# A change to a kernel

A Trainium2 kernel in Tile. Each change is traced through the code before it is run; then its result is given, and at the end why.

## The inputs

From the reference program:

~~~python
D_MODEL = 2048
BATCH = 1
SEQ = 256
DEPTH = 1
S5_WIDTH = D_MODEL // 2
S5_GROUP = 16
S5_GROUPS = S5_WIDTH // S5_GROUP
S5_STATE = 64
DT_MIN = 1e-3
DT_MAX = 1e-1
S5_MAX_RE = -1e-4
HGRN_WIDTH = D_MODEL // 2
HGRN_EXPAND = 128
HGRN_HEADS = HGRN_WIDTH // HGRN_EXPAND
HGRN_HEAD_DIM = HGRN_EXPAND
HGRN_CHUNK = 64
D_FF = 5632
CONV_WIDTH = 3
RMS_EPS = 1e-6
N_IN = S5_WIDTH + 4 * HGRN_WIDTH + 2 * D_MODEL
kernel_name = 'hybrid_s5_hgrn2_gated_merge_block'
_first_inputs = setup_inputs
_narrow_inputs = setup_inputs
~~~

The reference program's inputs, by name, type and shape:

~~~text
x: float32 [1, 256, 2048]
ln_mix_g: float32 [1, 2048]
w_in: float32 [1, 2048, 9216]
s5_a_re: float32 [1, 64, 64]
s5_a_im: float32 [1, 64, 64]
s5_log_dt: float32 [1, 64]
s5_b_re: float32 [1, 64, 64, 16]
s5_b_im: float32 [1, 64, 64, 16]
s5_c_re: float32 [1, 64, 16, 64]
s5_c_im: float32 [1, 64, 16, 64]
s5_d: float32 [1, 64, 16]
s5_w_glu: float32 [1, 1024, 1024]
s5_b_glu: float32 [1, 1024]
w_proj_s5: float32 [1, 1024, 2048]
hgrn_lb_logits: float32 [2, 1024]
hgrn_norm_g: float32 [1, 1024]
w_proj_hgrn: float32 [1, 1024, 2048]
w_out: float32 [1, 2048, 2048]
ln_ffn_g: float32 [1, 2048]
w_up: float32 [1, 2048, 11264]
conv_w: float32 [1, 3, 11264]
conv_b: float32 [1, 11264]
w_down: float32 [1, 5632, 2048]
ln_final_g: float32 [2048]
~~~

## The kernel

This version passes the check below. Parts that the changes do not touch are left out, as marked.

~~~python
import math
from contextlib import ExitStack
import numpy as np
import concourse.bass as bass
import concourse.tile as tile
from concourse import mybir
from concourse._compat import with_exitstack
F32 = mybir.dt.float32
F32R = mybir.dt.float32r
I32 = mybir.dt.int32
U8 = mybir.dt.uint8
AF = mybir.ActivationFunctionType
ALU = mybir.AluOpType
P = 128
D = 2048
T = 256
NKC = D // P
WID = 1024
NF = 5632
EPS = 1e-6
S5_MAX_RE = -1e-4
TWO_PI = float(np.nextafter(np.float32(2 * math.pi), np.float32(0)))
HALF_PI = float(np.float32(math.pi / 2))
ROUND = 12582912.0
ROUND12 = 3072.0
C_ID, C_IOTA, C_IOTA16, C_GG, C_CM = 0, 128, 144, 160, 162
C_N = 166
LEVELS = (1, 2, 4, 8, 16, 32, 64)
# ... lines 29 to 44 left out
def _inv_two_pi():
    parts, rest = [], 1.0 / (2.0 * math.pi)
    for _ in range(3):
        e = math.floor(math.log2(rest))
        q = 2.0 ** (e - 11)
        v = math.floor(rest / q) * q
        parts.append(v)
        rest -= v
    return parts
# ... lines 54 to 61 left out
):
    nc = tc.nc
    V, A, G, S, PE = nc.vector, nc.scalar, nc.gpsimd, nc.sync, nc.tensor
    LA = 2
    LOAD_AHEAD = 6
    CREDIT = 1.4
    cst = ctx.enter_context(tc.tile_pool(name="cst", bufs=1))
    wp = ctx.enter_context(tc.tile_pool(name="wp", bufs=1))
    up = ctx.enter_context(tc.tile_pool(name="up", bufs=1))
    tp = ctx.enter_context(tc.tile_pool(name="tp", bufs=1))
    psm = ctx.enter_context(tc.tile_pool(name="psm", bufs=2, space=bass.MemoryType.PSUM))
    psb = ctx.enter_context(tc.tile_pool(name="psb", bufs=1, space=bass.MemoryType.PSUM))
    psx = ctx.enter_context(tc.tile_pool(name="psx", bufs=2, space=bass.MemoryType.PSUM))
    dram = ctx.enter_context(tc.tile_pool(name="dram", bufs=1, space=bass.MemoryType.DRAM))
    N_UNITS = 26
    uid = [0]
    def unit(dt=F32):
        uid[0] += 1
        return up.tile([P, 1024], dt, tag="u4", name=f"u{uid[0]}", bufs=N_UNITS)
    def tmp(dt=F32):
        uid[0] += 1
        return tp.tile([P, 512], dt, tag="tmp", name=f"t{uid[0]}", bufs=6)
    def reload_tile():
        uid[0] += 1
        return tp.tile([P, 512], F32, tag="rl", name=f"rl{uid[0]}", bufs=2)
    def scratch():
        uid[0] += 1
        return dram.tile([P, 512], F32, name=f"d{uid[0]}")
    def axbank():
        uid[0] += 1
        return psx.tile([P, 512], F32, tag="ax", name=f"ax{uid[0]}")
    def v3(t, n):
        return t.rearrange("p (a b) -> p a b", a=n)
    class Chunks:
        def __init__(self, n, dt=F32):
            self.units = [unit(dt) for _ in range(n // 4)]
        def at(self, k, n=1):
            return self.units[k // 4][:, (k % 4) * T:(k % 4 + n) * T]
    cf = cst.tile([P, C_N], F32, name="cf")
    S.dma_start(out=cf, in_=cst_f)
    ident = cf[:, C_ID:C_ID + P]
    x_tok = [[unit() for _ in range(2)] for _ in range(2)]
# ... lines 104 to 111 left out
    packA, packB = pack[0:104, 0:P], pack[0:64, P:2 * P]
    packC = [pack[0:P if i < 2 else 96, (2 + i) * P:(3 + i) * P] for i in range(3)]
    def rows(ap):
        return ap.rearrange("o (r c) -> (o r) c", c=P)
    A.dma_start(out=packA[0:16, :], in_=rows(ln_mix_g))
    A.dma_start(out=packA[16:32, :], in_=rows(lb_logits))
    G.dma_start(out=packA[32:40, :], in_=s5_d.rearrange("o (r g) c -> (o r) (g c)", g=8))
    G.dma_start(out=packA[40:48, :], in_=rows(b_glu))
    G.dma_start(out=packA[48:56, :], in_=rows(norm_g))
    A.dma_start(out=packA[56:72, :], in_=rows(ln_ffn_g))
    A.dma_start(out=packA[72:104, :], in_=a_re.rearrange("o (q g) p -> (o q) (g p)", g=2))
    A.dma_start(out=packB[0:32, :], in_=a_im.rearrange("o (q g) p -> (o q) (g p)", g=2))
    ldt = pack[0:64, 5 * P:5 * P + 2]
    G.dma_start(out=ldt[32:64, :], in_=log_dt.rearrange("o (q g) -> (o q) g", g=2))
    cw_rows = conv_w.rearrange("o j (r c) -> (o j r) c", c=P)
    G.dma_start(out=packC[0], in_=cw_rows[0:128, :])
    G.dma_start(out=packC[1], in_=cw_rows[128:256, :])
    G.dma_start(out=packC[2][0:8, :], in_=cw_rows[256:264, :])
    G.dma_start(out=packC[2][8:96, :], in_=rows(conv_b))
    masks = cst.tile([P, len(LEVELS), P], U8, name="masks")
    mraw = unit()
    G.dma_start(out=v3(mraw[:, 0:len(LEVELS) * P], len(LEVELS)), in_=cst_m)
    G.tensor_copy(masks, v3(mraw[:, 0:len(LEVELS) * P], len(LEVELS)))
    ones = cst.tile([P, P], F32, name="ones")
    G.memset(ones, 1.0)
    epsc = cst.tile([P, 1], F32, name="epsc")
    G.memset(epsc, EPS)
    halfpi = cst.tile([P, 1], F32, name="halfpi")
    G.memset(halfpi, HALF_PI)
    colA = cst.tile([P, 104], F32, name="colA")
    colB = cst.tile([P, 64], F32, name="colB")
    colC = cst.tile([P, 352], F32, name="colC")
    g_mix = colA[:, 0:16]
    d_col = colA[:, 32:40]
    bglu_col = colA[:, 40:48]
    ng_col = colA[:, 48:56]
    g_ffn = colA[:, 56:72]
    lb_col = cst.tile([P, 8], F32, name="lb_col")
    oml_col = cst.tile([P, 8], F32, name="oml_col")
    def conv_col(j, n):
        return colC[:, j * 88 + n:j * 88 + n + 1]
# ... lines 153 to 155 left out
    jobs = [0]
    def weight_step(src, mm, need=None, extra_load=None):
        st = Step()
        st.src, st.mm, st.need, st.extra_load = src, mm, need, extra_load
        st.after = None
        steps.append(st)
        return st
    def load_step(st):
        uid[0] += 1
        st.w = wp.tile([P, 1024], F32, tag="wr", name=f"wr{uid[0]}", bufs=4)
        S.dma_start(out=v3(st.w, st.src.shape[1]), in_=st.src)
    def split_step(st):
        uid[0] += 1
        st.wh = wp.tile([P, 1024], F32R, tag="wh", name=f"wh{uid[0]}", bufs=LA + 1)
        st.wl = wp.tile([P, 1024], F32R, tag="wl", name=f"wl{uid[0]}", bufs=LA + 1)
        A.copy(st.wh, st.w)
        V.tensor_tensor(out=st.wl, in0=st.w, in1=st.wh.bitcast(F32), op=ALU.subtract)
    def split_pair(hi, lo, src):
        A.copy(hi, src)
        V.tensor_tensor(out=lo, in0=src, in1=hi.bitcast(F32), op=ALU.subtract)
    def new_job():
        jobs[0] += 1
        return jobs[0]
    def mm_bank():
        uid[0] += 1
        return psm.tile([P, 2, 512], F32, tag="mm", name=f"mm{uid[0]}")
    def fm_job(wap, c0, nkc, xs, epi, need=None, extra_load=None):
        job = new_job()
        box = {}
        ng = nkc // 4
        for g in range(ng):
            def mm(st, g=g):
                if g == 0:
                    box["ps"] = mm_bank()
                ps = box["ps"]
                wh, wl = v3(st.wh, 4), v3(st.wl, 4)
                for j in range(2):
                    for k in range(4):
                        kc = 4 * g + k
                        xh, xl = xs(kc)
                        cols = slice(j * P, (j + 1) * P)
                        first, last = kc == 0, kc == nkc - 1
                        PE.matmul(ps[:, j, :T], wh[:, k, cols], xh, start=first, stop=False)
                        PE.matmul(ps[:, j, :T], wh[:, k, cols], xl, start=False, stop=False)
                        PE.matmul(ps[:, j, :T], wl[:, k, cols], xh, start=False, stop=last)
            src = wap[0, g * 512:(g + 1) * 512, c0:c0 + 256].rearrange("(k p) c -> p k c", p=P)
            st = weight_step(src, mm, need(g) if need else None, extra_load if g == 0 else None)
        st.after = (job, lambda: epi(box["ps"]))
        return job
    def tm_job(wap, c0, width, nkc, kper, xs, epi, need=None, extra_load=None):
        job = new_job()
        box = {}
        ng = nkc // kper
        for g in range(ng):
            def mm(st, g=g):
                if g == 0:
                    box["ps"] = mm_bank()
                ps = box["ps"]
                wh, wl = v3(st.wh, kper), v3(st.wl, kper)
                for k in range(kper):
                    kc = kper * g + k
                    xh, xl = xs(kc)
                    first, last = kc == 0, kc == nkc - 1
                    for j in range(2):
                        tok = slice(j * P, (j + 1) * P)
                        o = ps[:, j, :width]
                        PE.matmul(o, xh[:, tok], wh[:, k, :], start=first, stop=False)
                        PE.matmul(o, xl[:, tok], wh[:, k, :], start=False, stop=False)
                        PE.matmul(o, xh[:, tok], wl[:, k, :], start=False, stop=last)
            src = wap[0, g * kper * P:(g + 1) * kper * P, c0:c0 + width].rearrange("(k p) c -> p k c", p=P)
            st = weight_step(src, mm, need(g) if need else None, extra_load if g == 0 else None)
        st.after = (job, lambda: epi(box["ps"]))
        return job
    def rstd_of(dst, ssum, n, scale):
        v = cst.tile([P, n], F32, tag=f"rs_v{n}", name=f"rsv{uid[0]}")
        s = cst.tile([P, n], F32, tag=f"rs_s{n}", name=f"rss{uid[0]}")
        uid[0] += 1
        A.activation(out=s, in_=ssum, func=AF.Sqrt, bias=epsc, scale=scale)
        V.tensor_scalar(out=v, in0=ssum, scalar1=scale, scalar2=EPS, op0=ALU.mult, op1=ALU.add)
        V.reciprocal(out=dst, in_=s)
        V.tensor_tensor(out=s, in0=dst, in1=dst, op=ALU.mult)
        V.tensor_tensor(out=s, in0=s, in1=v, op=ALU.mult)
        V.tensor_scalar(out=s, in0=s, scalar1=-0.5, scalar2=1.5, op0=ALU.mult, op1=ALU.add)
        V.tensor_tensor(out=dst, in0=dst, in1=s, op=ALU.mult)
    def broadcast_rows(dst, r):
        ax = axbank()
        for j in range(2):
            dg = tp.tile([P, P], F32, tag="dg", name=f"dg{uid[0]}", bufs=2)
            uid[0] += 1
            V.tensor_scalar(out=dg, in0=ident, scalar1=r[:, j:j + 1], scalar2=None, op0=ALU.mult)
            PE.matmul(ax[:, j * P:(j + 1) * P], ones, dg, start=True, stop=True)
        V.tensor_copy(dst, ax[:, :T])
    hT_h = wp.tile([P, NKC, T], F32R, tag="actH", name="hT_h")
    hT_l = wp.tile([P, NKC, T], F32R, tag="actL", name="hT_l")
    R_bc = cst.tile([P, T], F32, name="R_bc")
    xT_dram = [scratch() for _ in range(8)]
    def x_phase():
        ss = cst.tile([P, 2, 4], F32, name="ss_x")
        for c in range(2):
            for j in range(2):
                for h in range(2):
                    junk = tmp()
                    A.activation(out=junk, in_=x_tok[j][c][:, h * 512:(h + 1) * 512], func=AF.Square,
                                 accum_out=ss[:, j, 2 * c + h:2 * c + h + 1])
        ssum = cst.tile([P, 2], F32, name="ssum_x")
        V.tensor_reduce(out=ssum, in_=ss, axis=mybir.AxisListType.X, op=ALU.add)
        r = cst.tile([P, 2], F32, name="r_x")
        rstd_of(r, ssum, 2, 1.0 / D)
        broadcast_rows(R_bc, r)
        ax = axbank()
        PE.transpose(ax[:, 0:104], packA, ident[:104, :104])
        V.tensor_copy(colA, ax[:, 0:104])
        for kp in range(8):
            ax = axbank()
            for a in range(2):
                kc = 2 * kp + a
                for j in range(2):
                    PE.transpose(ax[:, a * T + j * P:a * T + (j + 1) * P],
                                 x_tok[j][kc // 8][:, (kc % 8) * P:(kc % 8 + 1) * P], ident)
            xt = tmp()
            A.copy(xt, ax)
            A.dma_start(out=xT_dram[kp], in_=xt)
            h32 = tmp()
            for a in range(2):
                kc = 2 * kp + a
                V.scalar_tensor_tensor(out=h32[:, a * T:(a + 1) * T], in0=ax[:, a * T:(a + 1) * T],
                                       scalar=g_mix[:, kc:kc + 1], in1=R_bc, op0=ALU.mult, op1=ALU.mult)
            split_pair(hT_h[:, 2 * kp:2 * kp + 2, :], hT_l[:, 2 * kp:2 * kp + 2, :], v3(h32, 2))
    def xs_h(kc):
        return hT_h[:, kc, :], hT_l[:, kc, :]
    u_t = Chunks(8)
    act = {}
    def ensure(name, n=8):
        if name not in act:
            act[name] = Chunks(n)
        return act[name]
    def epi_u(p):
        def epi(ps):
            A.copy(v3(u_t.at(2 * p, 2), 2), ps[:, :, :T])
        return epi
    def epi_q(p):
        def epi(ps):
            A.activation(out=v3(ensure("q").at(2 * p, 2), 2), in_=ps[:, :, :T], func=AF.Silu)
        return epi
    def epi_f(p):
        def epi(ps):
            f, k = ensure("f"), ensure("k")
            t1, t2 = tmp(), tmp()
            A.activation(out=v3(t1, 2), in_=ps[:, :, :T], func=AF.Sigmoid)
            A.activation(out=v3(t2, 2), in_=ps[:, :, :T], func=AF.Sigmoid, scale=-1.0)
            for a in range(2):
                n = 2 * p + a
                A.activation(out=f.at(n), in_=t1[:, a * T:(a + 1) * T], func=AF.Identity,
                             scale=oml_col[:, n:n + 1], bias=lb_col[:, n:n + 1])
                A.activation(out=k.at(n), in_=t2[:, a * T:(a + 1) * T], func=AF.Copy, scale=oml_col[:, n:n + 1])
        return epi
    def epi_spill(dst, func):
        def epi(ps):
            t = tmp()
            A.activation(out=v3(t, 2), in_=ps[:, :, :T], func=func)
            A.dma_start(out=dst, in_=t)
        return epi
    def epi_v(p):
        def epi(ps):
            if "v" not in act:
                act["v"] = [unit(), unit()]
            for j in range(2):
                A.copy(act["v"][j][:, p * 256:(p + 1) * 256], ps[:, j, :256])
        return epi
    g_dram = [scratch() for _ in range(4)]
    gs_dram = [scratch() for _ in range(8)]
    gh_dram = [scratch() for _ in range(8)]
    for p in range(4):
        fm_job(w_in, 0 + 256 * p, 16, xs_h, epi_u(p))
    for p in range(4):
        fm_job(w_in, 1024 + 256 * p, 16, xs_h, epi_q(p))
    for p in range(4):
        fm_job(w_in, 4096 + 256 * p, 16, xs_h, epi_spill(g_dram[p], AF.Silu))
    for p in range(4):
        fm_job(w_in, 2048 + 256 * p, 16, xs_h, epi_f(p))
    for p in range(8):
        fm_job(w_in, 5120 + 256 * p, 16, xs_h, epi_spill(gs_dram[p], AF.Sigmoid))
    for p in range(4):
        tm_job(w_in, 3072 + 256 * p, 256, 16, 4, xs_h, epi_v(p))
    for p in range(8):
        fm_job(w_in, 7168 + 256 * p, 16, xs_h, epi_spill(gh_dram[p], AF.Sigmoid))
    def sp_tiles():
        store = unit()
        n = [0]
        def new(dt=F32):
            i = n[0]
            n[0] += 1
            assert i < 32
            t = store[:, i * 32:(i + 1) * 32]
            return t if dt == F32 else t.bitcast(dt)
        return new
    def exp_parts(new, xin):
        w = xin.shape[1]
        def nw(dt=F32):
            return new(dt)[:, 0:w]
        xc, n, t, r, e, si = nw(), nw(), nw(), nw(), nw(), nw(I32)
        V.tensor_scalar(out=xc, in0=xin, scalar1=-88.0, scalar2=88.3, op0=ALU.max, op1=ALU.min)
        V.tensor_scalar(out=n, in0=xc, scalar1=1.4426950408889634, scalar2=ROUND, op0=ALU.mult, op1=ALU.add)
        V.tensor_scalar(out=n, in0=n, scalar1=-ROUND, scalar2=None, op0=ALU.add)
        V.scalar_tensor_tensor(out=r, in0=n, scalar=-0.693359375, in1=xc, op0=ALU.mult, op1=ALU.add)
        V.scalar_tensor_tensor(out=r, in0=n, scalar=2.12194440e-4, in1=r, op0=ALU.mult, op1=ALU.add)
        V.tensor_scalar(out=t, in0=r, scalar1=1.9875691500e-4, scalar2=1.3981999507e-3, op0=ALU.mult, op1=ALU.add)
# ... lines 363 to 365 left out
        V.tensor_tensor(out=t, in0=t, in1=r, op=ALU.mult)
        V.tensor_tensor(out=t, in0=t, in1=r, op=ALU.mult)
        V.tensor_tensor(out=e, in0=t, in1=r, op=ALU.add)
        V.tensor_scalar(out=si, in0=n, scalar1=127.0, scalar2=8388608.0, op0=ALU.add, op1=ALU.mult)
        return e, si.bitcast(F32)
    def side_s5():
        V.tensor_copy(packB[32:64, :].rearrange("q (g p) -> q g p", g=2),
                      ldt[32:64, :].unsqueeze(2).to_broadcast([32, 2, 64]))
        ax = axbank()
        PE.transpose(ax[:, 0:64], packB, ident[:64, :64])
        V.tensor_copy(colB, ax[:, 0:64])
        ax = axbank()
# ... lines 378 to 385 left out
        V.tensor_tensor(out=m, in0=l0, in1=l1, op=ALU.max)
        z = new()[:, 0:16]
        V.tensor_tensor(out=z[:, 0:8], in0=l0, in1=m, op=ALU.subtract)
        V.tensor_tensor(out=z[:, 8:16], in0=l1, in1=m, op=ALU.subtract)
        e, s = exp_parts(new, z)
        V.scalar_tensor_tensor(out=z, in0=e, scalar=1.0, in1=s, op0=ALU.add, op1=ALU.mult)
        V.tensor_tensor(out=e0, in0=z[:, 0:8], in1=z[:, 8:16], op=ALU.add)
        V.reciprocal(out=e1, in_=e0)
        V.tensor_tensor(out=lb_col, in0=z[:, 0:8], in1=e1, op=ALU.mult)
        V.tensor_scalar(out=oml_col, in0=lb_col, scalar1=-1.0, scalar2=1.0, op0=ALU.mult, op1=ALU.add)
# ... lines 396 to 399 left out
        V.tensor_scalar(out=lam_re, in0=colA[:, 72:104], scalar1=S5_MAX_RE, scalar2=None, op0=ALU.min)
        e, s = exp_parts(new, colB[:, 32:64])
        V.scalar_tensor_tensor(out=dt_, in0=e, scalar=1.0, in1=s, op0=ALU.add, op1=ALU.mult)
        V.tensor_tensor(out=la, in0=lam_re, in1=dt_, op=ALU.mult)
        V.tensor_tensor(out=th, in0=lam_im, in1=dt_, op=ALU.mult)
        yield 2.5
        e, s = exp_parts(new, la)
        mag_c = cst.tile([P, 32], F32, name="mag")
        V.scalar_tensor_tensor(out=mag_c, in0=e, scalar=1.0, in1=s, op0=ALU.add, op1=ALU.mult)
        V.tensor_tensor(out=em1, in0=e, in1=s, op=ALU.mult)
        V.scalar_tensor_tensor(out=em1, in0=s, scalar=-1.0, in1=em1, op0=ALU.add, op1=ALU.add)
# ... lines 411 to 413 left out
        t1, thh, thl, hi, lo, ph, pr = (new2() for _ in range(7))
        V.tensor_scalar(out=t1, in0=th, scalar1=4097.0, scalar2=None, op0=ALU.mult)
        V.tensor_tensor(out=thh, in0=t1, in1=th, op=ALU.subtract)
        V.tensor_tensor(out=thh, in0=t1, in1=thh, op=ALU.subtract)
        V.tensor_tensor(out=thl, in0=th, in1=thh, op=ALU.subtract)
        for i, (src, c) in enumerate(((thh, c1), (thh, c2), (thl, c1))):
# ... lines 420 to 430 left out
        V.scalar_tensor_tensor(out=lo, in0=thl, scalar=c2, in1=lo, op0=ALU.mult, op1=ALU.add)
        V.scalar_tensor_tensor(out=lo, in0=th, scalar=c3, in1=lo, op0=ALU.mult, op1=ALU.add)
        V.tensor_scalar(out=pr, in0=hi, scalar1=ROUND, scalar2=ROUND, op0=ALU.add, op1=ALU.subtract)
        V.tensor_tensor(out=hi, in0=hi, in1=pr, op=ALU.subtract)
        yield 2.5
        V.tensor_tensor(out=ph, in0=hi, in1=lo, op=ALU.add)
        V.tensor_scalar(out=pr, in0=ph, scalar1=-0.5, scalar2=0.5, op0=ALU.max, op1=ALU.min)
        sn, sh, cm1, nr, ni, den, cr, ci = (new2() for _ in range(8))
        A.activation(out=sn, in_=pr, func=AF.Sin, scale=TWO_PI)
        A.activation(out=sh, in_=pr, func=AF.Sin, scale=TWO_PI / 2)
        V.tensor_tensor(out=sh, in0=sh, in1=sh, op=ALU.mult)
        V.tensor_scalar(out=cm1, in0=sh, scalar1=-2.0, scalar2=None, op0=ALU.mult)
# ... lines 443 to 458 left out
        AB = unit()
# ... lines 460 to 473 left out
        BB = unit()
# ... lines 475 to 486 left out
        CT = {}
        for nm, src, col in (("r", c_re, C_CM), ("i", c_im, C_CM + 2)):
# ... lines 489 to 491 left out
            X = unit()
# ... lines 493 to 500 left out
            for half in range(2):
# ... lines 502 to 505 left out
                sl = slice(half * 512, half * 512 + 512)
                A.copy(CT[nm][:, sl], ax)
                if nm == "r":
                    A.mul(CT["nr"][:, sl], ax, -1.0)
            yield 0.2
        zmat = [tp.tile([P, 640], F32, tag="zu", name=f"zmat{i}", bufs=3) for i in range(2)]
        for i in range(2):
            G.memset(zmat[i], 0.0)
        def tables(ct):
            w, r = unit(), unit()
            q0 = 4 * ct
            w4 = w.rearrange("p (q i j) -> p q i j", q=4, i=16)
            V.tensor_tensor(out=w4, in0=tabA[:, q0:q0 + 4, :].unsqueeze(3).to_broadcast([P, 4, 16, 16]),
                            in1=tabB[:, q0:q0 + 4, :].unsqueeze(2).to_broadcast([P, 4, 16, 16]), op=ALU.add)
            V.tensor_scalar(out=r, in0=w, scalar1=ROUND, scalar2=ROUND, op0=ALU.add, op1=ALU.subtract)
            V.tensor_tensor(out=w, in0=w, in1=r, op=ALU.subtract)
            sn, cs = unit(), unit()
            A.activation(out=r, in_=w, func=AF.Abs)
            A.activation(out=sn, in_=w, func=AF.Sin, scale=TWO_PI)
            A.activation(out=cs, in_=r, func=AF.Sin, scale=-TWO_PI, bias=halfpi)
            return sn, cs
        def b_place(ct):
            for i, bb in enumerate((bb_r, bb_i)):
                zv = v3(zmat[i], 4)
                for h in range(2):
                    V.tensor_scalar(out=zv[:, :, 16 * h:16 * h + 16], in0=bb[:, 4 * ct:4 * ct + 4, :],
                                    scalar1=cf[:, C_GG + h:C_GG + h + 1], scalar2=None, op0=ALU.mult)
        def b_trans(ct):
            Bh, Bl = unit(F32R), unit(F32R)
            for i in range(2):
                ax = axbank()
                for qq in range(4):
                    PE.transpose(ax[:, qq * P:(qq + 1) * P], zmat[i][:, qq * P:(qq + 1) * P], ident)
                split_pair(Bh[:, i * 512:(i + 1) * 512], Bl[:, i * 512:(i + 1) * 512], ax)
            ul = unit(F32R)
            split_pair(ul[:, 0:T], ul[:, T:2 * T], u_t.at(ct))
            return Bh, Bl, ul
        def b_proj(Bh, Bl, ul, pair):
            bu = psb.tile([P, 2, 512], F32, tag="bu", name=f"bu{uid[0]}")
            uid[0] += 1
            uh, ulo = ul[:, 0:T], ul[:, T:2 * T]
            for a in range(2):
                for i in range(2):
                    qq = 2 * pair + a
                    c = slice(i * 512 + qq * P, i * 512 + (qq + 1) * P)
                    o = bu[:, a, i * T:(i + 1) * T]
                    PE.matmul(o, Bh[:, c], uh, start=True, stop=False)
                    PE.matmul(o, Bh[:, c], ulo, start=False, stop=False)
                    PE.matmul(o, Bl[:, c], uh, start=False, stop=True)
            return bu
        tab = tables(0)
        b_place(0)
        yield 3.5
        Bm = b_trans(0)
        yield 1.6
        for ct in range(8):
            rot = []
            sn, cs = tab
            for pair in range(2):
                bu = b_proj(*Bm, pair)
                yield 0.0
                if pair == 1 and ct < 7:
                    b_place(ct + 1)
                    tab = tables(ct + 1)
                    yield 3.2
                b4 = bu.rearrange("p a (c t) -> p a c t", c=2)
                csb = v3(cs, 4)[:, 2 * pair:2 * pair + 2, :].unsqueeze(2).to_broadcast([P, 2, 2, T])
                snb = v3(sn, 4)[:, 2 * pair:2 * pair + 2, :].unsqueeze(2).to_broadcast([P, 2, 2, T])
                m1, m2, m3 = unit(), unit(), unit()
                def f4(t):
                    return t.rearrange("p (a c t) -> p a c t", a=2, c=2)
                V.tensor_tensor(out=f4(m1), in0=b4, in1=csb, op=ALU.mult)
                V.tensor_tensor(out=f4(m2), in0=b4, in1=snb, op=ALU.mult)
                yield 2.3
                V.tensor_tensor(out=f4(m1)[:, :, 0, :], in0=f4(m1)[:, :, 0, :], in1=f4(m2)[:, :, 1, :], op=ALU.add)
                V.tensor_tensor(out=f4(m1)[:, :, 1, :], in0=f4(m1)[:, :, 1, :], in1=f4(m2)[:, :, 0, :],
                                op=ALU.subtract)
                for a in range(2):
                    q = 4 * ct + 2 * pair + a
                    for i in range(2):
                        sl = slice(a * 512 + i * T, a * 512 + (i + 1) * T)
                        V.tensor_tensor_scan(out=m2[:, sl], data0=mag_c[:, q:q + 1].to_broadcast([P, T]),
                                             data1=m1[:, sl], initial=0.0, op0=ALU.mult, op1=ALU.add)
                yield 2.6
                V.tensor_tensor(out=f4(m1), in0=f4(m2), in1=csb, op=ALU.mult)
                V.tensor_tensor(out=f4(m3), in0=f4(m2), in1=snb, op=ALU.mult)
                rot.append((m1, m3))
                yield 2.3
                if pair == 1 and ct < 7:
                    Bm = b_trans(ct + 1)
                    yield 1.6
            ax = axbank()
# ... lines 598 to 606 left out
            if ct % 4 == 3:
# ... lines 608 to 610 left out
                split_pair(zh, zl, un)
                act.setdefault("z", []).append((zh, zl))
                yield 1.5
            yield 0.4
    def side_hgrn():
        q, k, f = act["q"], act["k"], act["f"]
        PM, TM = {}, {}
        for hg in range(2):
            Q, K, F = q.units[hg], k.units[hg], f.units[hg]
            for hp in range(2):
                PM[hg, hp] = unit()
        def pview(hg, hp):
            return PM[hg, hp][:, 0:768].rearrange("p (h x t) -> p h x t", h=2, x=3)
        def scores(hg, hp):
            ax = axbank()
            Qv, Kv = v3(q.units[hg], 4), v3(k.units[hg], 4)
            for a in range(2):
                for j in range(2):
                    h = 2 * hp + a
                    c = (2 * a + j) * P
                    PE.matmul(ax[:, c:c + P], Kv[:, h, j * P:(j + 1) * P], Qv[:, h, j * P:(j + 1) * P],
                              start=True, stop=True)
            return ax.rearrange("p (h x t) -> p h x t", h=2, x=2)
# ... lines 634 to 644 left out
        TS = [unit(), unit()]
# ... lines 646 to 679 left out
        oss = cst.tile([P, 16], F32, name="o_ss")
# ... lines 681 to 699 left out
        rs = cst.tile([P, 16], F32, name="o_rs")
# ... lines 701 to 725 left out
    def pair_of(name):
        def xs(kc):
            hi, lo = act[name][kc // 4]
            c = slice((kc % 4) * T, (kc % 4 + 1) * T)
            return hi[:, c], lo[:, c]
        return xs
    def epi_glu(p):
        def epi(ps):
            if "z2" not in act:
                act["z2"] = [(unit(F32R), unit(F32R)) for _ in range(2)]
            t = tmp()
            for a in range(2):
                A.activation(out=t[:, a * T:(a + 1) * T], in_=ps[:, a, :T], func=AF.Sigmoid,
                             bias=bglu_col[:, 2 * p + a:2 * p + a + 1])
            z2 = tmp()
            V.tensor_tensor(out=z2, in0=t, in1=u_t.at(2 * p, 2), op=ALU.mult)
            hi, lo = act["z2"][p // 2]
            c = slice((p % 2) * 512, (p % 2 + 1) * 512)
            split_pair(hi[:, c], lo[:, c], z2)
# ... lines 745 to 749 left out
    box = {}
    def load_into(key, src):
        def f():
            box[key] = reload_tile()
            S.dma_start(out=box[key], in_=src)
        return f
    def epi_ps5(p):
        def epi(ps):
            m = ensure("m1", 16)
            V.tensor_tensor(out=v3(m.at(2 * p, 2), 2), in0=ps[:, :, :T], in1=v3(box["gs", p], 2), op=ALU.mult)
        return epi
    def epi_phg(p):
        def epi(ps):
            if "m" not in act:
                act["m"] = [(unit(F32R), unit(F32R)) for _ in range(4)]
            m = act["m1"].at(2 * p, 2)
            t = tmp()
            V.tensor_tensor(out=v3(t, 2), in0=ps[:, :, :T], in1=v3(box["gh", p], 2), op=ALU.mult)
            V.tensor_tensor(out=t, in0=t, in1=m, op=ALU.add)
            hi, lo = act["m"][p // 2]
            c = slice((p % 2) * 512, (p % 2 + 1) * 512)
            split_pair(hi[:, c], lo[:, c], t)
        return epi
# ... lines 773 to 780 left out
    ss2 = cst.tile([P, 2, 8], F32, name="ss2")
    def epi_out(p):
        def epi(ps):
            if p == 0:
                act["gh"] = wp.tile([P, NKC, T], F32R, tag="actH", name="x2g_h")
                act["gl"] = wp.tile([P, NKC, T], F32R, tag="actL", name="x2g_l")
                x2tok.extend([[unit(), unit()] for _ in range(2)])
            x2 = tmp()
            V.tensor_tensor(out=v3(x2, 2), in0=ps[:, :, :T], in1=v3(box["xT", p], 2), op=ALU.add)
            for a in range(2):
                n = 2 * p + a
                xa = x2[:, a * T:(a + 1) * T]
                A.activation(out=act["gh"][:, n, :], in_=xa, func=AF.Copy, scale=g_ffn[:, n:n + 1])
                V.scalar_tensor_tensor(out=act["gl"][:, n, :], in0=xa, scalar=g_ffn[:, n:n + 1],
                                       in1=act["gh"][:, n, :].bitcast(F32), op0=ALU.mult, op1=ALU.subtract)
            def second():
                ax = axbank()
                for j in range(2):
                    for a in range(2):
                        PE.transpose(ax[:, (2 * j + a) * P:(2 * j + a + 1) * P],
                                     x2[:, a * T + j * P:a * T + (j + 1) * P], ident)
                for j in range(2):
                    dst = x2tok[j][p // 4][:, (p % 4) * 256:(p % 4 + 1) * 256]
                    A.copy(dst, ax[:, j * 256:(j + 1) * 256])
                    junk = tmp()
                    A.activation(out=junk[:, 0:256], in_=dst, func=AF.Square, accum_out=ss2[:, j, p:p + 1])
                if p == 7:
                    ssum = cst.tile([P, 2], F32, name="ssum_2")
                    V.tensor_reduce(out=ssum, in_=ss2, axis=mybir.AxisListType.X, op=ALU.add)
                    r = cst.tile([P, 2], F32, name="r_2")
                    rstd_of(r, ssum, 2, 1.0 / D)
                    act["R2"] = cst.tile([P, T], F32, name="R2_bc")
                    broadcast_rows(act["R2"], r)
            return second
# ... lines 815 to 819 left out
    NUB = 3
    ubufs = []
    ubi = [0]
    gates = {}
    def xs_x2(kc):
        return act["gh"][:, kc, :], act["gl"][:, kc, :]
    def epi_up(p, half):
        def epi(ps):
            if len(ubufs) < NUB:
                ubufs.append(tp.tile([P, 2, 2 + T], F32, tag="zu", name=f"ub{len(ubufs)}", bufs=3))
                G.memset(ubufs[-1][:, :, 0:2], 0.0)
            ub = ubufs[ubi[0] % NUB]
            ubi[0] += 1
            V.tensor_tensor(out=ub[:, :, 2:2 + T], in0=ps[:, :, :T],
                            in1=act["R2"].unsqueeze(1).to_broadcast([P, 2, T]), op=ALU.mult)
            acc = tmp()
            for a in range(2):
                n = half * 44 + 2 * p + a
                av = acc[:, a * T:(a + 1) * T]
                A.activation(out=av, in_=ub[:, a, 0:T], func=AF.Identity, scale=conv_col(0, n), bias=colC[:, 264 + n:265 + n])
                V.scalar_tensor_tensor(out=av, in0=ub[:, a, 1:1 + T], scalar=conv_col(1, n), in1=av, op0=ALU.mult, op1=ALU.add)
                V.scalar_tensor_tensor(out=av, in0=ub[:, a, 2:2 + T], scalar=conv_col(2, n), in1=av, op0=ALU.mult, op1=ALU.add)
            if half == 0:
                A.activation(out=acc, in_=acc, func=AF.Silu)
                gates[p] = acc
            else:
                g = gates.pop(p)
                V.tensor_tensor(out=acc, in0=acc, in1=g, op=ALU.mult)
                if p % 2 == 0:
                    act.setdefault("a", []).append((unit(F32R), unit(F32R)))
                hi, lo = act["a"][p // 2]
                c = slice((p % 2) * 512, (p % 2 + 1) * 512)
                split_pair(hi[:, c], lo[:, c], acc)
        return epi
# ... lines 854 to 858 left out
    ss3 = cst.tile([P, 2, 4], F32, name="ss3")
    gfin = {}
    def load_gfin(b):
        def f():
            gfin[b] = reload_tile()
            S.dma_start(out=gfin[b], in_=ln_final_g[b * 512:(b + 1) * 512].unsqueeze(0).partition_broadcast(P))
        return f
    def epi_down(b):
        def epi(ps):
            for j in range(2):
                xv = x2tok[j][b // 2][:, (b % 2) * 512:(b % 2 + 1) * 512]
                V.tensor_tensor(out=xv, in0=ps[:, j, :], in1=xv, op=ALU.add)
                junk = tmp()
                A.activation(out=junk, in_=xv, func=AF.Square, accum_out=ss3[:, j, b:b + 1])
                V.tensor_tensor(out=xv, in0=xv, in1=gfin[b], op=ALU.mult)
            if b == 3:
                ssum = cst.tile([P, 2], F32, name="ssum_3")
                V.tensor_reduce(out=ssum, in_=ss3, axis=mybir.AxisListType.X, op=ALU.add)
                r = cst.tile([P, 2], F32, name="r_3")
                rstd_of(r, ssum, 2, 1.0 / D)
                for c in range(2):
                    for j in range(2):
                        xv = x2tok[j][c]
                        if j == 0:
                            V.tensor_scalar(out=xv, in0=xv, scalar1=r[:, j:j + 1], scalar2=None, op0=ALU.mult)
                        else:
                            A.activation(out=xv, in_=xv, func=AF.Copy, scale=r[:, j:j + 1])
                        (S if j == 0 else A).dma_start(out=out[0, j * P:(j + 1) * P, c * 1024:(c + 1) * 1024], in_=xv)
        return epi
    for b in range(4):
        tm_job(w_down, 512 * b, 512, 44, 2, pair_of("a"), epi_down(b),
               need=lambda g: up_jobs[g], extra_load=load_gfin(b))
    later = []
    done = set()
    def run_later(upto=None, i=None):
        while later:
            due, job, fn = later[0]
            if not ((upto is not None and job <= upto) or (i is not None and due <= i)):
                break
            later.pop(0)
            nxt = fn()
            if nxt is not None:
                later.append((due + 1, job, nxt))
                later.sort(key=lambda e: (e[0], e[1]))
    sides = [["s5", side_s5, None], ["hgrn", side_hgrn, None]]
    credit = [0.0]
    U_DONE = 16
    HG_READY = 96
    def side_run(i, force=None):
        while sides:
            name, fn, gen = sides[0]
            if force is None and credit[0] <= 0:
                return
            if force is not None and force in done:
                return
            if name == "hgrn" and force is None and i < HG_READY:
                credit[0] = 0.0
                return
            if gen is None:
                gen = sides[0][2] = fn()
            try:
                credit[0] -= next(gen)
            except StopIteration:
                done.add(name)
                sides.pop(0)
    for i in range(min(LOAD_AHEAD, len(steps))):
        load_step(steps[i])
    x_phase()
    for i in range(LA):
        split_step(steps[i])
    for i, st in enumerate(steps):
# ... lines 930 to 941 left out
        st.mm(st)
        if st.after is not None:
            job, fn = st.after
            later.append((i + 1, job, fn))
        if i >= U_DONE or not sides or sides[0][0] != "s5":
            credit[0] = min(credit[0] + CREDIT, 6.0)
            side_run(i)
    run_later(i=len(steps) + 10)
_INS = ['x', 'ln_mix_g', 'w_in', 's5_a_re', 's5_a_im', 's5_log_dt', 's5_b_re', 's5_b_im', 's5_c_re', 's5_c_im',
        's5_d', 's5_w_glu', 's5_b_glu', 'w_proj_s5', 'hgrn_lb_logits', 'hgrn_norm_g', 'w_proj_hgrn',
        'w_out', 'ln_ffn_g', 'w_up', 'conv_w', 'conv_b', 'w_down', 'ln_final_g']
_OUTS = [((1, 256, 2048), 'float32')]
def kernel(**inputs):
# ... lines 955 to 963 left out
    for name, a in named:
        arrays[f"in_{name}_dram"] = a
        args.append(nc.dram_tensor(f"in_{name}_dram", a.shape, _mybir.dt.from_np(a.dtype), kind="ExternalInput").ap())
    for i, (shape, dtype) in enumerate(_OUTS):
        dt = _mybir.dt.from_np(_np.dtype(dtype))
        args.append(nc.dram_tensor(f"out_{i}_dram", shape, dt, kind="ExternalOutput").ap())
# ... lines 970 to 975 left out
~~~

## The check

Each version is built for the chip and then run in the instruction-level simulator with its race detector on. The run must end, and the outputs must be finite and agree with the reference within bounds. A version can fail by a data race, a semaphore race, a deadlock, NaN or inf, wrong values, a read of memory that it has not written, or a refusal by the build. The simulator fills memory that was never written with NaN and refuses most reads of bytes that still belong to an earlier tile. Tile gives a tile its slot at its first write; tiles of one tag take their slots in the order in which the code first writes them, while other ready work may be reordered; a deadlock over slots is found when the kernel is built.

## Change 1, to the kernel above

~~~diff
--- before.py
+++ after.py
@@ -212,13 +212,13 @@
                     box["ps"] = mm_bank()
                 ps = box["ps"]
                 wh, wl = v3(st.wh, kper), v3(st.wl, kper)
-                for k in range(kper):
-                    kc = kper * g + k
-                    xh, xl = xs(kc)
-                    first, last = kc == 0, kc == nkc - 1
-                    for j in range(2):
-                        tok = slice(j * P, (j + 1) * P)
-                        o = ps[:, j, :width]
+                for j in range(2):
+                    tok = slice(j * P, (j + 1) * P)
+                    o = ps[:, j, :width]
+                    for k in range(kper):
+                        kc = kper * g + k
+                        xh, xl = xs(kc)
+                        first, last = kc == 0, kc == nkc - 1
                         PE.matmul(o, xh[:, tok], wh[:, k, :], start=first, stop=False)
                         PE.matmul(o, xl[:, tok], wh[:, k, :], start=False, stop=False)
                         PE.matmul(o, xh[:, tok], wl[:, k, :], start=False, stop=last)
@@ -250,37 +250,46 @@
     R_bc = cst.tile([P, T], F32, name="R_bc")
     xT_dram = [scratch() for _ in range(8)]
     def x_phase():
+        warm = cst.tile([P, 1], F32, name="warm")
+        A.activation(out=warm, in_=epsc, func=AF.Sqrt)
+        ax = axbank()
+        PE.transpose(ax[:, 0:104], packA, ident[:104, :104])
+        V.tensor_copy(colA, ax[:, 0:104])
         ss = cst.tile([P, 2, 4], F32, name="ss_x")
-        for c in range(2):
+        xT = Chunks(NKC)
+        for c in range(4):
             for j in range(2):
-                for h in range(2):
-                    junk = tmp()
-                    A.activation(out=junk, in_=x_tok[j][c][:, h * 512:(h + 1) * 512], func=AF.Square,
-                                 accum_out=ss[:, j, 2 * c + h:2 * c + h + 1])
+                xc = x_tok[j][c // 2][:, (c % 2) * 512:(c % 2 + 1) * 512]
+                junk = tmp()
+                acc = ss[:, j, c:c + 1]
+                if j == 0:
+                    A.activation(out=junk, in_=xc, func=AF.Square, accum_out=acc)
+                else:
+                    V.scalar_tensor_tensor(out=junk, in0=xc, scalar=1.0, in1=xc, op0=ALU.mult, op1=ALU.mult,
+                                           accum_out=acc)
+            for b in range(2):
+                kp = 2 * c + b
+                ax = axbank()
+                for a in range(2):
+                    kc = 2 * kp + a
+                    for j in range(2):
+                        PE.transpose(ax[:, a * T + j * P:a * T + (j + 1) * P],
+                                     x_tok[j][kc // 8][:, (kc % 8) * P:(kc % 8 + 1) * P], ident)
+                A.copy(xT.at(2 * kp, 2), ax)
         ssum = cst.tile([P, 2], F32, name="ssum_x")
         V.tensor_reduce(out=ssum, in_=ss, axis=mybir.AxisListType.X, op=ALU.add)
         r = cst.tile([P, 2], F32, name="r_x")
         rstd_of(r, ssum, 2, 1.0 / D)
         broadcast_rows(R_bc, r)
-        ax = axbank()
-        PE.transpose(ax[:, 0:104], packA, ident[:104, :104])
-        V.tensor_copy(colA, ax[:, 0:104])
         for kp in range(8):
-            ax = axbank()
-            for a in range(2):
-                kc = 2 * kp + a
-                for j in range(2):
-                    PE.transpose(ax[:, a * T + j * P:a * T + (j + 1) * P],
-                                 x_tok[j][kc // 8][:, (kc % 8) * P:(kc % 8 + 1) * P], ident)
-            xt = tmp()
-            A.copy(xt, ax)
-            A.dma_start(out=xT_dram[kp], in_=xt)
             h32 = tmp()
             for a in range(2):
                 kc = 2 * kp + a
-                V.scalar_tensor_tensor(out=h32[:, a * T:(a + 1) * T], in0=ax[:, a * T:(a + 1) * T],
+                V.scalar_tensor_tensor(out=h32[:, a * T:(a + 1) * T], in0=xT.at(kc),
                                        scalar=g_mix[:, kc:kc + 1], in1=R_bc, op0=ALU.mult, op1=ALU.mult)
             split_pair(hT_h[:, 2 * kp:2 * kp + 2, :], hT_l[:, 2 * kp:2 * kp + 2, :], v3(h32, 2))
+        for kp in range(8):
+            G.dma_start(out=xT_dram[kp], in_=xT.at(2 * kp, 2))
     def xs_h(kc):
         return hT_h[:, kc, :], hT_l[:, kc, :]
     u_t = Chunks(8)
@@ -331,14 +340,14 @@
         fm_job(w_in, 1024 + 256 * p, 16, xs_h, epi_q(p))
     for p in range(4):
         fm_job(w_in, 4096 + 256 * p, 16, xs_h, epi_spill(g_dram[p], AF.Silu))
+    for p in range(8):
+        fm_job(w_in, 5120 + 256 * p, 16, xs_h, epi_spill(gs_dram[p], AF.Sigmoid))
     for p in range(4):
         fm_job(w_in, 2048 + 256 * p, 16, xs_h, epi_f(p))
     for p in range(8):
-        fm_job(w_in, 5120 + 256 * p, 16, xs_h, epi_spill(gs_dram[p], AF.Sigmoid))
+        fm_job(w_in, 7168 + 256 * p, 16, xs_h, epi_spill(gh_dram[p], AF.Sigmoid))
     for p in range(4):
         tm_job(w_in, 3072 + 256 * p, 256, 16, 4, xs_h, epi_v(p))
-    for p in range(8):
-        fm_job(w_in, 7168 + 256 * p, 16, xs_h, epi_spill(gh_dram[p], AF.Sigmoid))
     def sp_tiles():
         store = unit()
         n = [0]
@@ -508,9 +517,15 @@
                 if nm == "r":
                     A.mul(CT["nr"][:, sl], ax, -1.0)
             yield 0.2
-        zmat = [tp.tile([P, 640], F32, tag="zu", name=f"zmat{i}", bufs=3) for i in range(2)]
-        for i in range(2):
-            G.memset(zmat[i], 0.0)
+        zmat = cst.tile([P, 2 * P], F32, name="zmat")
+        G.memset(zmat, 0.0)
+        zero = unit()
+        G.memset(zero, 0.0)
+        ul2 = unit(F32R)
+        Bhl = [[unit(F32R) for _ in range(2)] for _ in range(2)]
+        for pr_ in Bhl:
+            for t_ in pr_:
+                G.tensor_copy(t_, zero)
         def tables(ct):
             w, r = unit(), unit()
             q0 = 4 * ct
@@ -519,25 +534,26 @@
                             in1=tabB[:, q0:q0 + 4, :].unsqueeze(2).to_broadcast([P, 4, 16, 16]), op=ALU.add)
             V.tensor_scalar(out=r, in0=w, scalar1=ROUND, scalar2=ROUND, op0=ALU.add, op1=ALU.subtract)
             V.tensor_tensor(out=w, in0=w, in1=r, op=ALU.subtract)
-            sn, cs = unit(), unit()
             A.activation(out=r, in_=w, func=AF.Abs)
-            A.activation(out=sn, in_=w, func=AF.Sin, scale=TWO_PI)
-            A.activation(out=cs, in_=r, func=AF.Sin, scale=-TWO_PI, bias=halfpi)
-            return sn, cs
+            A.activation(out=w, in_=w, func=AF.Sin, scale=TWO_PI)
+            A.activation(out=r, in_=r, func=AF.Sin, scale=-TWO_PI, bias=halfpi)
+            return w, r
         def b_place(ct):
             for i, bb in enumerate((bb_r, bb_i)):
-                zv = v3(zmat[i], 4)
+                zv = zmat[:, i * P:(i + 1) * P].rearrange("p (q h c) -> p q h c", q=4, h=2)
                 for h in range(2):
-                    V.tensor_scalar(out=zv[:, :, 16 * h:16 * h + 16], in0=bb[:, 4 * ct:4 * ct + 4, :],
+                    V.tensor_scalar(out=zv[:, :, h, :], in0=bb[:, 4 * ct:4 * ct + 4, :],
                                     scalar1=cf[:, C_GG + h:C_GG + h + 1], scalar2=None, op0=ALU.mult)
         def b_trans(ct):
-            Bh, Bl = unit(F32R), unit(F32R)
+            Bh, Bl = Bhl[ct % 2]
+            ax = axbank()
             for i in range(2):
-                ax = axbank()
-                for qq in range(4):
-                    PE.transpose(ax[:, qq * P:(qq + 1) * P], zmat[i][:, qq * P:(qq + 1) * P], ident)
-                split_pair(Bh[:, i * 512:(i + 1) * 512], Bl[:, i * 512:(i + 1) * 512], ax)
-            ul = unit(F32R)
+                PE.transpose(ax[:, i * P:(i + 1) * P], zmat[:, i * P:(i + 1) * P], ident)
+            for qq in range(4):
+                rs_ = slice(32 * qq, 32 * qq + 32)
+                c = slice(qq * P, (qq + 1) * P)
+                split_pair(v3(Bh, 2)[rs_, :, c], v3(Bl, 2)[rs_, :, c], v3(ax[:, 0:2 * P], 2)[rs_])
+            ul = ul2[:, (ct % 2) * 512:(ct % 2 + 1) * 512]
             split_pair(ul[:, 0:T], ul[:, T:2 * T], u_t.at(ct))
             return Bh, Bl, ul
         def b_proj(Bh, Bl, ul, pair):
@@ -556,6 +572,7 @@
         tab = tables(0)
         b_place(0)
         yield 3.5
+        yield "u"
         Bm = b_trans(0)
         yield 1.6
         for ct in range(8):
@@ -571,7 +588,7 @@
                 b4 = bu.rearrange("p a (c t) -> p a c t", c=2)
                 csb = v3(cs, 4)[:, 2 * pair:2 * pair + 2, :].unsqueeze(2).to_broadcast([P, 2, 2, T])
                 snb = v3(sn, 4)[:, 2 * pair:2 * pair + 2, :].unsqueeze(2).to_broadcast([P, 2, 2, T])
-                m1, m2, m3 = unit(), unit(), unit()
+                m1, m2 = unit(), unit()
                 def f4(t):
                     return t.rearrange("p (a c t) -> p a c t", a=2, c=2)
                 V.tensor_tensor(out=f4(m1), in0=b4, in1=csb, op=ALU.mult)
@@ -588,8 +605,8 @@
                                              data1=m1[:, sl], initial=0.0, op0=ALU.mult, op1=ALU.add)
                 yield 2.6
                 V.tensor_tensor(out=f4(m1), in0=f4(m2), in1=csb, op=ALU.mult)
-                V.tensor_tensor(out=f4(m3), in0=f4(m2), in1=snb, op=ALU.mult)
-                rot.append((m1, m3))
+                V.tensor_tensor(out=f4(m2), in0=f4(m2), in1=snb, op=ALU.mult)
+                rot.append((m1, m2))
                 yield 2.3
                 if pair == 1 and ct < 7:
                     Bm = b_trans(ct + 1)
@@ -826,7 +843,7 @@
     def epi_up(p, half):
         def epi(ps):
             if len(ubufs) < NUB:
-                ubufs.append(tp.tile([P, 2, 2 + T], F32, tag="zu", name=f"ub{len(ubufs)}", bufs=3))
+                ubufs.append(tp.tile([P, 2, 2 + T], F32, tag="zu", name=f"ub{len(ubufs)}", bufs=NUB))
                 G.memset(ubufs[-1][:, :, 0:2], 0.0)
             ub = ubufs[ubi[0] % NUB]
             ubi[0] += 1
@@ -871,19 +888,22 @@
                 junk = tmp()
                 A.activation(out=junk, in_=xv, func=AF.Square, accum_out=ss3[:, j, b:b + 1])
                 V.tensor_tensor(out=xv, in0=xv, in1=gfin[b], op=ALU.mult)
+            if b == 2:
+                warm = cst.tile([P, 1], F32, name="warm3")
+                A.activation(out=warm, in_=epsc, func=AF.Sqrt)
             if b == 3:
                 ssum = cst.tile([P, 2], F32, name="ssum_3")
                 V.tensor_reduce(out=ssum, in_=ss3, axis=mybir.AxisListType.X, op=ALU.add)
                 r = cst.tile([P, 2], F32, name="r_3")
                 rstd_of(r, ssum, 2, 1.0 / D)
-                for c in range(2):
-                    for j in range(2):
-                        xv = x2tok[j][c]
-                        if j == 0:
+                for j in range(2):
+                    for c in range(4):
+                        xv = x2tok[j][c // 2][:, (c % 2) * 512:(c % 2 + 1) * 512]
+                        if c % 2 == 0:
                             V.tensor_scalar(out=xv, in0=xv, scalar1=r[:, j:j + 1], scalar2=None, op0=ALU.mult)
                         else:
                             A.activation(out=xv, in_=xv, func=AF.Copy, scale=r[:, j:j + 1])
-                        (S if j == 0 else A).dma_start(out=out[0, j * P:(j + 1) * P, c * 1024:(c + 1) * 1024], in_=xv)
+                        (S if c % 2 == 0 else A).dma_start(out=out[0, j * P:(j + 1) * P, c * 512:(c + 1) * 512], in_=xv)
         return epi
     for b in range(4):
         tm_job(w_down, 512 * b, 512, 44, 2, pair_of("a"), epi_down(b),
@@ -900,13 +920,13 @@
             if nxt is not None:
                 later.append((due + 1, job, nxt))
                 later.sort(key=lambda e: (e[0], e[1]))
-    sides = [["s5", side_s5, None], ["hgrn", side_hgrn, None]]
+    sides = [["s5", side_s5, None, None], ["hgrn", side_hgrn, None, None]]
     credit = [0.0]
-    U_DONE = 16
-    HG_READY = 96
+    S5_START = 2
+    HG_READY = 98
     def side_run(i, force=None):
         while sides:
-            name, fn, gen = sides[0]
+            name, fn, gen, _ = sides[0]
             if force is None and credit[0] <= 0:
                 return
             if force is not None and force in done:
@@ -916,8 +936,17 @@
                 return
             if gen is None:
                 gen = sides[0][2] = fn()
+            if sides[0][3] == "u":
+                if i <= 16:
+                    credit[0] = min(credit[0], 0.0)
+                    return
+                sides[0][3] = None
             try:
-                credit[0] -= next(gen)
+                c = next(gen)
+                if c == "u":
+                    sides[0][3] = c
+                else:
+                    credit[0] -= c
             except StopIteration:
                 done.add(name)
                 sides.pop(0)
@@ -943,7 +972,7 @@
         if st.after is not None:
             job, fn = st.after
             later.append((i + 1, job, fn))
-        if i >= U_DONE or not sides or sides[0][0] != "s5":
+        if i >= S5_START:
             credit[0] = min(credit[0] + CREDIT, 6.0)
             side_run(i)
     run_later(i=len(steps) + 10)
~~~

### Trace

1. Hunks in order.
- `tm_job`: loops become `j` outer, `k` inner, on the two banks of `ps`.
- `x_phase`: adds `warm`; moves the packA transpose up; adds `xT = Chunks(NKC)` (4 `u4` units); half the squares go to VectorE with `accum_out`; `h32` reads `xT`; the stores go to the GpSimd queue.
- Job order becomes u, q, g, gs, f, gh, v.
- `zmat` moves to `cst` as [P,256]; adds `zero`, `ul2` and four `Bhl` units. `tables` works in place, `b_place`/`b_trans` are compacted, `yield "u"` is added, and `m3` is gone.
- `zu` keeps only the `ub` tiles. `epi_down` adds `warm3` and stores in quarters.
- Sides start at step 2, with a gate at 16 and `HG_READY = 98`.

2. `tm_job`. `o = ps[:, j, :width]` gives each `j` a 2 KiB bank of a [P,2,512] F32 tile. For `kc == 0`, `start=first` holds on one matmul per bank, and every later one adds. At kper=4, g=3, k=3, kc=15, the third matmul carries `stop`. For `w_down` (kper=2, nkc=44, width 512) the pattern is the same. The Trainium skill's PSUM page limits the clear to the bank written, so j=1's start leaves j=0's sum alone.

3. `x_phase` indices. c=0 gives kp 0,1 and kc 0..3, in `x_tok[j][0]` columns 0..511. c=3 gives kp 6,7 and kc 12..15, in `x_tok[j][1]`. `xT.at(2*kp, 2)` at kp=7 is `units[3][:, 512:1024]`. Each `xT` half is written by `A.copy(xT.at(2 * kp, 2), ax)` before `h32` and the DMA read it. `g_mix` is a view of `colA`, written earlier than before. `epsc` is filled before `warm` reads it. The eight `ss` columns are each written once.

4. VectorE square: (x·1)·x, with its sum in `acc`. Both inputs are the same SBUF slice, so there is no quadrant mismatch. VectorE's accumulator output is described, but the Trainium skill does not say in so many words that this instruction sums it. A small risk remains.

5. Do the new B matrices hold the old values? Old: block stride 160, read in slices of 128, so block qq sits at column 32qq+16h+c of its slice. New: `"p (q h c) -> p q h c"` with h=2, c=16 puts it at 32q+16h+c. One transpose puts it on row 32qq+16h+c, and `v3(Bh, 2)[rs_, :, c]` writes rows 32qq..32qq+31, columns i·512+qq·128. Source and destination are both [32,2,128] and start at partition 0, 32, 64 or 96. Other rows hold the zeros from `G.tensor_copy(t_, zero)`, and each reuse of a buffer overwrites the same rows. The values are identical.

6. `ul2` halves: ct even uses 0:512, odd 512:1024. `b_trans(ct+1)` writes the half and the `Bhl` pair that `b_proj(ct)` does not read. In `tables`, `r = Abs(w)` precedes the overwrite of `w`. `m2 = m2*sn` comes after `m1 = m2*cs`. Tile tracks these orders.

7. Is `u_t` written before `b_trans(0)`? u covers steps 0..15, and its last epilogue is due at 16. `if i <= 16` returns, so the first pass is no earlier than i=17. The call order at a step is in lines left out, but 17 is past the due step.

8. `lb_col` and `oml_col` come early in `side_s5`; f epilogues are now due from step 84. That is later than before, so safe. The gs and gh spills use their own DRAM tiles.

9. When does hgrn start relative to v? S5 from the gate costs 1.6 + 8·19.6 − 4.8 + 3.0 = 156.6. At 1.4 per step it ends no earlier than about step 16+112 = 128. The v jobs span 128..143, with the last epilogue due at 144, at most about 16 steps after hgrn can start. The passing code gave `HG_READY = 96` with v due at 112. The first read of `act["v"]` is in lines left out, so this stays open.

10. Space. `zu` goes from 3·2560 = 7680 to 3·2080 = 6240 bytes, saving 1440. `cst` gains 1024 for `zmat` and two [P,1] tiles of a few bytes. There is no growth; `u4` stays at 26.

11. Do 26 `u4` slots suffice? Take ct=5, pair 1. Segments before ct=5 cost 1.6+98+1.5 = 101.1. The m1/m2 segment starts once 111.5 is spent, no earlier than step 96. f and k (4 units) are complete in trace order by then (second units due at 92). Live: u 2, q 2, f 2, k 2, z 2, CT 3, tabA/tabB/bb at least 2, making 15. `Bhl` and `ul2` add 5, making 20. `tab(5)` and `tab(6)` add 4, making 24. Pair 0's `m1, m2` make 26, and pair 1's `m1, m2` would make 28.

12. Is that a cycle? Pair 0's tiles end at the output matmuls into `ax`. Those need `CT`, pair 0's products and an `ax` bank. The bank queue ahead holds only `b_trans(6)`, which writes the existing `Bhl[0]` and `ul2` and needs no new slot. These are ready, and ready work may be reordered ahead of the blocked write. If pair 0's matmuls come first in lines 598 to 606, two slots free and the count closes at exactly 26. If those lines interleave pairs or need a new unit first, the build is stuck. For ct=6, `Bhl[0]` has its last read in `b_proj` before `tables(7)`, so the plain count is 26.

13. Other ct values. At ct=4 pair 1 (spent 91.9, step 82) f and k have no unit yet, giving 24. At ct=7 there is no next table. At hgrn start the S5 units drain, and v's two come later than before. Early on, `xT` and `x_tok` (8 units) are released by x-phase work that needs no later unit.

14. Side loop. Unpacking four fields matches `sides`. `"u"` is never subtracted from credit. The 512-wide final stores cover columns 0..2047 for both j; each follows its own scaling write in trace order, and `r` is complete. `warm3` reads `epsc` only.

15. Weighing. No race or wrong index appears. The riskiest access is pair 1's `m1, m2 = unit(), unit()` at ct=5, which relies on pair 0's output matmuls running ahead; a slot deadlock is the leading failure. Next is an early `act["v"]` read. The forecast leans towards a pass, resting on `Bh, Bl = Bhl[ct % 2]` needing no new slot.

Verdict before the run: it passes the check (chance of passing: 62 in 100).

### Result

The version deadlocked.

~~~text
DeadlockException: Deadlock detected!
Tile rl632_6346 (needed by I-6347, InstDMACopy from kernel.py::771) is waiting for a slot of tag 'rl' of pool 'tp' (bufs=2); all of that tag's slots are held by rl612_6184, rl624_6267.
Tile u427_4244 (needed by I-4246, InstTensorTensor from kernel.py::595) is waiting for a slot of tag 'u4' of pool 'up' (bufs=26); all of that tag's slots are held by u110_814, u136_1059, u137_1060, u144_1110, u148_1127, u149_1128, u150_1129, u151_1130, u152_1131, u157_1154, u158_1155, u15_132, u16_133, u344_3388, u345_3389, u361_3547, u362_3548, u363_3549, u364_3550, u371_3631, u372_3632, u402_3983, u403_3984, u418_4171, u419_4172, u426_4243.
Tile bu447_4504 (needed by I-4505, InstMatmult from kernel.py::568) is waiting for a slot of tag 'bu' of pool 'psb' (bufs=1); all of that tag's slots are held by bu416_4154.
Tile mm544_5542 (needed by I-5543, InstMatmult from kernel.py::222) is waiting for a slot of tag 'mm' of pool 'psm' (bufs=2); all of that tag's slots are held by mm513_5234, mm524_5367.
Tile wh546_5570 (needed by I-5572, InstTensorCopy from kernel.py::171) is waiting for a slot of tag 'wh' of pool 'wp' (bufs=3); all of that tag's slots are held by wh531_5447, wh540_5499, wh543_5536.
Tile wr545_5568 (needed by I-5569, InstDMACopy from kernel.py::166) is waiting for a slot of tag 'wr' of pool 'wp' (bufs=4); all of that tag's slots are held by wr528_5415, wr530_5445, wr539_5497, wr542_5534.
If the tiles on a line above must be live at the same time, raise bufs= for their tag or give some of them another tag.
  line 999, in kernel: with _tile.TileContext(nc) as tc:
~~~

## Trying a fix

Steps 11 and 12 found it: at ct=5 the second pair's `m2`, `u427`, needs a 27th `u4` slot while `u402`, `u403` are still held, likely by left-out interleaved output matmuls. One slot must go; the doubled `Bhl`, among `u148` to `u152`, can give two.

~~~diff
--- before.py
+++ after.py
@@ -523,5 +523,5 @@
         G.memset(zero, 0.0)
         ul2 = unit(F32R)
-        Bhl = [[unit(F32R) for _ in range(2)] for _ in range(2)]
+        Bhl = [[unit(F32R) for _ in range(2)] for _ in range(1)]
         for pr_ in Bhl:
             for t_ in pr_:
@@ -546,5 +546,5 @@
                                     scalar1=cf[:, C_GG + h:C_GG + h + 1], scalar2=None, op0=ALU.mult)
         def b_trans(ct):
-            Bh, Bl = Bhl[ct % 2]
+            Bh, Bl = Bhl[0]
             ax = axbank()
             for i in range(2):
~~~

The ct=5 peak falls from 27 to 25 of 26, and ct=6 and ct=7 stay at about 25. `b_trans(ct + 1)` comes in the code after both `b_proj` calls of ct, so its writes wait only for earlier reads and no cycle is added; the zeros survive because the same rows are rewritten. No space is added. What the deadlock may have hidden is the hgrn side: its slots, or a read of `act["v"]` before all v epilogues. Chance of passing: 79 in 100.

The patched version passed the check.

The pass confirms that with one `Bhl` pair the `u4` slots suffice, and that neither the hgrn slots nor an early `act["v"]` read hid a second fault. It does not prove the exact counts; that the output matmuls are interleaved was a guess at left-out lines. The figure of about 25 for `ct` 7 was too high for that point: no next table is made there, `tabA`/`tabB` have had their last read, and once pair 1's `b_proj` has read `Bhl` and `ul2`, the same count gives 19 at pair 1's `m1, m2`, or 21 with v live. The patched version was not run on a chip. It cures the shortage and gives up the pair's double buffering: `b_trans(ct + 1)` now rewrites it only after ct's `b_proj` reads. `ul2` keeps its halves.

## Why change 1 failed

A slot stays held until the last use of its tile is done. The earlier kernel made `Bh, Bl = unit(F32R), unit(F32R)` and `ul` for each `ct`, so all three could be freed once pair 1's `b_proj` had run. By the same count that point then needed 23 slots, or 25 with v live. Keeping five units across iterations removed that margin.

On a chip. The build stops while the instructions are being ordered, so no program exists and nothing reaches a chip.

The trace in hindsight. Step 12 had the right tag, `ct` and pair, then let the matmuls on pair 0's tiles run ahead: "two slots free and the count closes at exactly 26". The printed code places `ax = axbank()` for that output after the `for pair` loop. The step did not establish that those matmuls could finish with pair 0 before pair 1's products exist, and it said so with an "if", yet step 15 leaned towards a pass that relies on it.

Step 11's 28 is one too high: it charged at least two setup units where the holders leave room for one. With that base, less `tabA`/`tabB`, whose last read is in `tables(7)`, `ct` 6 needs 24, not the 26 of step 12. Step 13's statement that f and k have no unit at `ct` 4, pair 1 is likely false too. By creation order `u361` to `u364` are likely f and k, made before `u371` and `u372`, likely `tab` for `ct` 5, which precede that pair's `m1, m2`. With the first unit of each written, that point needs 25, not 24.

Step 10's "There is no growth" speaks of pool bytes and misses that lifetimes grew: three units released in each `ct` became five held across them.

Step 9's open question about `act["v"]` played no part in the failure, and the patched version passed with that order of jobs unchanged.

To carry over. When per-iteration tiles of a shared tag become buffers kept across iterations, recount the live slots at each allocation in the loop. Do not credit slots whose readers are written after that allocation unless it is shown that those readers can finish first.
